# A change to a kernel

A Trainium2 kernel in Tile. Each change is traced through the code before it is run; then its result is given, and at the end why.

## The inputs

From the reference program:

~~~python
D_MODEL = 1024
BATCH = 1
SEQ = 1024
DEPTH = 1
A_HEADS = 4
A_QK_DIM = 64
A_V_DIM = 2 * A_QK_DIM
A_WIDTH = A_HEADS * A_V_DIM
B_PAIRS = ((128, 1), (512, 4), (2048, 16))
B_GROUPS = len(B_PAIRS)
B_HEADS = 4
B_HEAD_DIM = 128
B_WIDTH = B_HEADS * B_HEAD_DIM
B_BLOCK = 128
Q_BLOCK = 128
A_Q_COLS = A_HEADS * 2 * A_QK_DIM
A_K_COLS = A_HEADS * 2 * A_QK_DIM
A_V_COLS = A_HEADS * A_V_DIM
B_COLS = B_GROUPS * B_WIDTH
GATE_COLS = 2 * D_MODEL
IN_COLS = A_Q_COLS + A_K_COLS + A_V_COLS + 3 * B_COLS + GATE_COLS
D_FF = 2816
CONV_WIDTH = 3
ROPE_THETA = 10000.0
NORM_EPS = 1e-6
kernel_name = "hybrid_diffattn_dilated_convglu"
_drawn_inputs = setup_inputs
def setup_inputs(seed: int = 0) -> dict:
    key = jax.random.key(seed)
    ks = jax.random.split(key, 20)
    f32 = jnp.float32
    def nrm(k, shape, scale):
        return jax.random.normal(k, shape, f32) * scale
    def gain(k, shape):
        return 1.0 + 0.05 * jax.random.normal(k, shape, f32)
    x = jax.random.normal(ks[0], (BATCH, SEQ, D_MODEL), f32)
    offset = jax.random.randint(ks[1], (BATCH, 1), 0, 1024, dtype=jnp.int32)
    positions = (offset + jnp.arange(SEQ, dtype=jnp.int32)[None, :]).astype(jnp.int32)
    return {
        "x": x,
        "positions": positions,
        "pre_mix_g": gain(ks[2], (DEPTH, D_MODEL)),
        "w_in": nrm(ks[3], (DEPTH, D_MODEL, IN_COLS), D_MODEL ** -0.5),
        "diff_lambda": nrm(ks[4], (DEPTH, 4, A_QK_DIM), 0.1),
        "diff_head_g": gain(ks[5], (DEPTH, A_V_DIM)),
        "w_a_out": nrm(ks[6], (DEPTH, A_WIDTH, D_MODEL), A_WIDTH ** -0.5),
        "w_b_out": nrm(ks[7], (DEPTH, B_WIDTH, D_MODEL), B_WIDTH ** -0.5),
        "w_mix_out": nrm(ks[8], (DEPTH, D_MODEL, D_MODEL), D_MODEL ** -0.5),
        "post_mix_g": gain(ks[9], (DEPTH, D_MODEL)),
        "pre_ffn_g": gain(ks[10], (DEPTH, D_MODEL)),
        "w_up": nrm(ks[11], (DEPTH, D_MODEL, 2 * D_FF), D_MODEL ** -0.5),
        "conv_w": nrm(ks[12], (DEPTH, CONV_WIDTH, 2 * D_FF), CONV_WIDTH ** -0.5),
        "conv_b": nrm(ks[13], (DEPTH, 2 * D_FF), 0.01),
        "w_down": nrm(ks[14], (DEPTH, D_FF, D_MODEL), D_FF ** -0.5),
        "post_ffn_g": gain(ks[15], (DEPTH, D_MODEL)),
    }
def setup_inputs(seed=0):
    import zlib
    import numpy as np
    out = dict(_drawn_inputs(seed))
    spreads = {}
    factors = {'diff_lambda': 23.854, 'conv_b': 6.946}
    for name, (base, spread) in spreads.items():
        noise = np.random.default_rng([zlib.crc32(name.encode()), seed]).standard_normal(out[name].shape)
        drawn = base * np.exp(spread * noise) if base else spread * noise
        out[name] = __import__('jax').numpy.asarray(drawn.astype(out[name].dtype))
    for name, factor in factors.items():
        out[name] = (out[name] * factor).astype(out[name].dtype)
    return out
~~~

## The kernel

This version passes the check below. Parts that the changes do not touch are left out, as marked.

~~~python
import functools
import itertools
import math
from contextlib import ExitStack
import numpy as np
import concourse.bacc as bacc
import concourse.bass as bass
import concourse.tile as tile
from concourse import mybir
from concourse._compat import with_exitstack
from concourse.bass_utils import run_bass_kernel_spmd
from concourse.masks import make_identity
F32 = mybir.dt.float32
F32R = mybir.dt.float32r
I32 = mybir.dt.int32
AF = mybir.ActivationFunctionType
ALU = mybir.AluOpType
AX = mybir.AxisListType
PSUM = bass.MemoryType.PSUM
DRAM = bass.MemoryType.DRAM
P = 128
S = 1024
D = 1024
KC = D // P
AH, QK = 4, 64
BG, BH = 3, 4
DIL = (1, 4, 8)
FF = 2816
NF = FF // P
EPS = 1e-6
THETA = 10000.0
LAM_INIT = 0.8 - 0.6 * math.exp(0.0)
MAGIC = 12582912.0
C1 = 6.28125
C2 = 0.00193023681640625
C3 = 2 * math.pi - C1 - C2
NEG = -1.0e30
FULL = 3
NH = NF // 2
AHEAD, T1_AT, LAST = 4, 5, 7
MIX_UNITS = {3: (0,), 4: (1,), 5: (2, 4), 6: (3, 5), 7: (6, 7)}
START_GATES, A_FILLS, B_GATES = 2, ("pggg", "pvgg", "wpgg", "PVg"), 3
SLOTS = 18
LEFT_PAD = 32
FIRST_GATES = (0, 1, 2)
RSQRT_MAGIC = float(0x5F3759DF)
QA, KA, VA, QB, KB, VB, GT = 0, 512, 1024, 1536, 3072, 4608, 6144
def plan():
    order = [("t", GT + i * P) for i in FIRST_GATES]
    for pair in range(2):
        for h in (2 * pair, 2 * pair + 1):
            order += [("t", QA + h * P), ("t", KA + h * P)]
            if h % 2 == 0:
                order += [("v", VA + pair * 256, i) for i in range(2)]
    for pair in range(2):
        for g in range(BG):
            order += [("v", VB + g * 512 + pair * 256, i) for i in range(2)]
            for h in (2 * pair, 2 * pair + 1):
                order += [("t", QB + g * 512 + h * P), ("t", KB + g * 512 + h * P)]
    order += [("t", GT + i * P) for i in range(2 * KC) if i not in FIRST_GATES]
    return order
class Joined:
    def __init__(self, tiles):
        self.tiles = tiles
    def __getitem__(self, at):
        rows, cols = at
        n = cols.start // 512
        return self.tiles[n][rows, cols.start - n * 512 : cols.stop - n * 512]
@with_exitstack
def trunk(ctx: ExitStack, tc: tile.TileContext, a, out):
    nc = tc.nc
    dma = nc.sync.dma_start
    def open_pool(stack, name, bufs=1, side="left", **kw):
        if "space" not in kw:
            kw.update(side=side, reuse_waits="tile")
        return stack.enter_context(tc.tile_pool(name=name, bufs=bufs, **kw))
    edge = open_pool(ctx, "edge", side="right").tile([P, 24], F32, name="edge")
    cols, gpre, rstd = (edge[:, i * 8 : (i + 1) * 8] for i in range(3))
    const = open_pool(ctx, "const")
    tiny = open_pool(ctx, "tiny", bufs=4)
    wpool = open_pool(ctx, "wpool")
    dram = open_pool(ctx, "dram", space=DRAM)
    acc = open_pool(ctx, "acc", bufs=3, space=PSUM)
    pt = open_pool(ctx, "pt", bufs=2, space=PSUM)
    def psum(dt=F32, pool=acc, tag="acc"):
        return pool.tile([P, 512], dt, tag=tag, name=tag)
    raws_in = []
    def slot_w(pool=None, bufs=6):
        return [(pool or wpool).tile([P, 512], F32R, tag=t, name=n, bufs=bufs) for t, n in (("wh", "whi"), ("wl", "wlo"))]
    def load_raw(src):
        raw = raws_in[-1].tile([P, 512], F32, tag="raw", name="raw")
        dma(raw, src)
        return raw
    def load_unit(src, pool=None, tag="w", bufs=3, scale=None):
        if pool:
            hi, lo = (pool.tile([P, 1024], F32R, tag=t, name=n, bufs=bufs) for t, n in zip(tag, ("whi", "wlo")))
        else:
            hi, lo = (Joined(t) for t in zip(*(slot_w() for _ in range(2))))
        for sl in halves():
            raw = load_raw(src[:, sl])
            if scale is None:
                split(hi[:, sl], lo[:, sl], raw)
            else:
                nc.scalar.activation(hi[:, sl], raw, AF.Copy, scale=scale)
                nc.vector.scalar_tensor_tensor(lo[:, sl], raw, scale, hi[:, sl].bitcast(F32), op0=ALU.mult, op1=ALU.subtract)
        return hi, lo
    def sub(eng, lo, src, hi):
        eng.tensor_tensor(lo, src, hi.bitcast(F32), op=ALU.subtract)
    def split(hi, lo, src, eng=None):
        nc.scalar.activation(hi, src, AF.Copy)
        sub(eng or nc.vector, lo, src, hi)
    def mm3(o, sh, sl, mh, ml, first, last):
        nc.tensor.matmul(o, sh, mh, start=first, stop=False)
        nc.tensor.matmul(o, sl, mh, start=False, stop=False)
        nc.tensor.matmul(o, sh, ml, start=False, stop=last)
    def rsqrt(ss, n, pool, tag, eps=EPS):
        width = ss.shape[-1]
        v, y, w = (pool.tile([P, width], F32, tag=tag + c, name=tag + c) for c in "vyw")
        if isinstance(eps, float):
            nc.vector.tensor_scalar(v, ss, 1.0 / n, eps, op0=ALU.mult, op1=ALU.add)
        else:
            nc.vector.scalar_tensor_tensor(v, ss, 1.0 / n, eps, op0=ALU.mult, op1=ALU.add)
        nc.vector.tensor_scalar(y.bitcast(I32), v.bitcast(I32), -0.5, RSQRT_MAGIC, op0=ALU.mult, op1=ALU.add)
        f = 1.0
        for _ in range(3):
            if width == 1:
                nc.vector.tensor_scalar(w, y, y, v, op0=ALU.mult, op1=ALU.mult)
                nc.vector.tensor_scalar(y, w, -3.0 * f * f, y, op0=ALU.add, op1=ALU.mult)
            else:
                nc.vector.tensor_tensor(w, y, y, op=ALU.mult)
                nc.vector.tensor_tensor(w, w, v, op=ALU.mult)
                nc.vector.scalar_tensor_tensor(y, w, -3.0 * f * f, y, op0=ALU.add, op1=ALU.mult)
            f = -2.0 * f * f * f
        nc.vector.tensor_scalar(y, y, 1.0 / f, None, op0=ALU.mult)
        return y
    def halves():
        return [slice(i * 512, (i + 1) * 512) for i in range(2)]
    ident = const.tile([P, P], F32, name="ident")
    make_identity(nc, ident)
    ones = const.tile([P, LEFT_PAD], F32, name="ones")
    nc.vector.memset(ones, 1.0)
    half_pi = cols[:, 1:2]
    dma(gpre, a["pre_mix_g"])
    ghead = const.tile([P, 1], F32, name="ghead")
    tab_d = dram.tile([3, P, S], F32, name="tab_d")
    oa_d = dram.tile([AH, P, S], F32, name="oa_d")
    ob_d = dram.tile([BH, P, S], F32, name="ob_d")
    og_d = dram.tile([BH, BG, P, S], F32, name="og_d")
    st_d = dram.tile([BH, BG, 2, S], F32, name="st_d")
    e_d = dram.tile([BH, BG, S], F32, name="e_d")
    v_d = dram.tile([4, S, 256], F32, name="v_d")
    gt_d = dram.tile([2 * KC, P, S], F32, name="gt_d")
    x2_d = dram.tile([S, D], F32, name="x2_d")
    c_d = dram.tile([NF, P, S], F32, name="c_d")
    w_in, order = a["w_in"], plan()
    where = {k: i for i, k in enumerate(order)}
    xs = ExitStack()
    xg = open_pool(xs, "xg")
    xh = xg.tile([P, KC, S], F32R, name="xh")
    xl = xg.tile([P, KC, S], F32R, name="xl")
    def proj_t(col, evacuate):
        wh, wl = load_unit(w_in[where[("t", col)]])
        for half, sl in enumerate(halves()):
            ps = psum()
            for k in range(KC):
                w = slice(k * P, (k + 1) * P)
                mm3(ps, wh[:, w], wl[:, w], xh[:, k, sl], xl[:, k, sl], k == 0, k == KC - 1)
                if k == KC - 1:
                    evacuate(half, sl, ps)
                if k % 2:
                    yield 0.5
    def put_gate(i, sl, ps):
        t = rt.tile([P, 512], F32, tag="t2", name="gate")
        nc.vector.tensor_tensor(t, ps, rstd_row[:, sl], op=ALU.mult)
        nc.scalar.dma_start(gt_d[i][:, sl], t)
    def gate(i):
        return proj_t(GT + i * P, lambda half, sl, ps: put_gate(i, sl, ps))
    due, clock = [], [0]
    def later(n, fn):
        due.append((clock[0] + n, fn))
        due.sort(key=lambda d: d[0])
    def jobs(todo, weight=lambda i: 1):
        for i, fn in enumerate(todo):
            with tc.high_priority(offset=30):
                fn()
            clock[0] += 1
            n = sum(t <= clock[0] for t, _ in due)
            yield weight(i) / (n + 1)
            for _ in range(n):
                with tc.high_priority(offset=30):
                    due.pop(0)[1]()
                yield weight(i) / (n + 1)
    def rest_due(weight):
        n = len(due)
        while due:
            with tc.high_priority(offset=30):
                due.pop(0)[1]()
            yield weight / n
    def interleave(steps, weight, *fills):
        size = sum(n for _, n in fills)
        fill = itertools.chain(*(f for f, _ in fills))
        done = past = 0
        for w in steps:
            past += w
            while done * weight < size * past:
                piece = next(fill, None)
                if piece is None:
                    break
                done += piece
        for _ in fill:
            pass
    attn = ExitStack()
    rt = open_pool(attn, "rt", side="right", bufs=2)
    raws_in.append(rt)
    ps_s = open_pool(attn, "ps_s", bufs=2, space=PSUM)
    ps_o = open_pool(attn, "ps_o", space=PSUM)
    tabs = open_pool(attn, "tabs", side="right")
    rstd_row = tabs.tile([P, S], F32, name="rstd_row")
    slots = open_pool(attn, "slots", side="right")
    st_a = ExitStack()
    def slot(name, shape=(P, S), dt=F32R):
        return slots.tile(list(shape), dt, tag="slot", name=name, bufs=SLOTS)
    def new_tabs():
        return [tabs.tile([P, S], F32, tag=t, name=t) for t in ("cos", "sin")]
    def tables(sin, cos, tmp):
        pos = tmp.tile([P, S], I32, tag="kk", name="pos")
        ang = tmp.tile([P, S], F32, tag="ang", name="ang")
        kk = tmp.tile([P, S], F32, tag="kk", name="kk")
        dma(pos, a["positions"].partition_broadcast(P))
        nc.vector.tensor_copy(ang, pos)
        nc.vector.tensor_scalar(ang, ang, cols[:, 0:1], None, op0=ALU.mult)
        for dst, off in ((sin, 0.0), (cos, 0.25)):
# ... lines 233 to 241 left out
    def load_tabs(first, n):
        cos, sin = new_tabs()
        for q in range(P // n):
            to = slice(q * n, (q + 1) * n)
            dma(cos[to], tab_d[0][first : first + n])
            dma(sin[to], tab_d[1 if q % 2 else 2][first : first + n])
        return cos, sin
    nlam = const.tile([P, 1], F32, name="nlam")
    with ExitStack() as st0:
        prep = open_pool(st0, "prep")
        ssx = prep.tile([P, 8], F32, name="ssx")
        raws = [prep.tile([P, 1024], F32, tag=f"raw{n}", name="raw") for n in range(len(FIRST_GATES))]
        first = [[Joined(t) for t in zip(*(slot_w() for _ in range(2)))] for _ in FIRST_GATES]
        xts = {}
        def load_first(c0, c1):
            for n, i in enumerate(FIRST_GATES):
                dma(raws[n][:, c0:c1], w_in[where[("t", GT + i * P)]][:, c0:c1])
        def split_first(c0, c1):
            for n in range(len(FIRST_GATES)):
                split(*(t[:, c0:c1] for t in first[n]), raws[n][:, c0:c1], nc.gpsimd if n == 1 else None)
        def load_x(k, parts=1):
            xts[k] = prep.tile([P, S], F32, tag="xt", name="xt", bufs=3)
            for n in range(parts):
                sl = slice(n * S // parts, (n + 1) * S // parts)
                dma(xts[k][:, sl], a["xT"][k][:, sl])
        def split_x(k, parts=1):
            for n in range(parts):
                sl = slice(n * S // parts, (n + 1) * S // parts)
                nc.scalar.activation(xh[:, k, sl], xts[k][:, sl], AF.Copy, scale=gpre[:, k : k + 1])
                nc.vector.scalar_tensor_tensor(xl[:, k, sl], xts[k][:, sl], gpre[:, k : k + 1], xh[:, k, sl].bitcast(F32),
                                               op0=ALU.mult, op1=ALU.subtract)
        zeros = prep.tile([P, 256], F32, tag="kk", name="zeros")
# ... lines 274 to 298 left out
        for n, i in enumerate(FIRST_GATES):
            t = prep.tile([P, S], F32, tag=f"raw{n}", name="gate")
# ... lines 301 to 303 left out
        for m in range(8):
            t = prep.tile([P, D], F32, tag="xt", name="xn", bufs=3)
            dma(t, a["x"][m * P : (m + 1) * P, :])
            sq = prep.tile([P, D], F32, tag="kk", name="sq")
# ... lines 308 to 312 left out
        tab = [prep.tile([P, S], F32, tag="xt", name=n, bufs=3) for n in ("sin", "cos")]
        tables(*tab, prep)
        neg = prep.tile([P, S], F32, tag="xt", name="neg", bufs=3)
# ... lines 316 to 323 left out
        for t, to in zip((tab[1], tab[0], neg), tab_d):
            dma(to, t)
        cos_a, sin_a = load_tabs(64, 32)
        lv = prep.tile([P, 4 * QK], F32, name="lv")
        dma(lv, a["diff_lambda"].partition_broadcast(P))
        lp = prep.tile([P, 2, QK], F32, name="lp")
        lv4 = lv.rearrange("p (a b d) -> p a b d", a=2, b=2)
        nc.vector.tensor_tensor(lp, lv4[:, :, 0, :], lv4[:, :, 1, :], op=ALU.mult)
        ls = prep.tile([P, 2], F32, name="ls")
        nc.vector.tensor_reduce(ls, lp, axis=AX.X, op=ALU.add)
        le = prep.tile([P, 2], F32, name="le")
# ... lines 335 to 337 left out
    def rotated(ps, cos, sin, sl, quarter):
        t1 = rt.tile([P, 512], F32, tag="t1", name="t1")
        t2 = rt.tile([P, 512], F32, tag="t2", name="t2")
        for q in range(P // quarter):
            src, dst = slice((q ^ 1) * quarter, ((q ^ 1) + 1) * quarter), slice(q * quarter, (q + 1) * quarter)
            nc.scalar.activation(t1[dst], ps[src], AF.Copy)
        nc.vector.tensor_tensor(t2, ps, cos[:, sl], op=ALU.mult)
        nc.vector.tensor_tensor(t1, t1, sin[:, sl], op=ALU.mult)
        nc.vector.tensor_tensor(t2, t2, t1, op=ALU.add)
        return t2
    def v_tiles(i):
        return [slot(t, (P, 4, 256)) for t in ("vh", "vl")]
    def proj_v(col, res, wk=None, via=None, dil=1, ms=range(8)):
        us = [load_unit(w_in[where[("v", col, i)]]) for i in range(2)]
        for m in ms:
            ps = psum()[:, :256]
            tk = slice(m * P, (m + 1) * P)
            for k in range(KC):
                wh, wl = us[k // 4]
                w = slice((k % 4) * 256, (k % 4 + 1) * 256)
                nc.tensor.matmul(ps, xh[:, k, tk], wh[:, w], start=k == 0, stop=False)
                nc.tensor.matmul(ps, xl[:, k, tk], wh[:, w], start=False, stop=False)
                nc.tensor.matmul(ps, xh[:, k, tk], wl[:, w], start=False, stop=k == KC - 1)
                if k == KC // 2 - 1:
                    yield 0.5
            r = rstd[:, m : m + 1]
            if via is None:
                if m % 4 == 0:
                    res.append(v_tiles(m // 4))
                h, l = (t[:, m % 4] for t in res[-1])
                nc.scalar.activation(h, ps, AF.Copy, scale=r)
                nc.vector.scalar_tensor_tensor(l, ps, r, h.bitcast(F32), op0=ALU.mult, op1=ALU.subtract)
            else:
                if m % 2 == 0:
                    vr = wk.tile([P, 2, 256], F32, tag="vraw", name="vraw", bufs=2)
                nc.scalar.activation(vr[:, m % 2], ps, AF.Copy, scale=r)
                if m % 2:
                    nc.scalar.dma_start(via.rearrange("(m p) c -> p m c", p=P)[:, m - 1 : m + 1], vr)
            yield 0.5
        if via is not None:
            n = S // dil // P
            src = via.rearrange("(ih p r) c -> p r ih c", r=dil, ih=n)
            for i in range(2):
                v = slot("vperm", (P, 4 // n, n, 256), F32)
                for ih in range(n):
                    dma(v[:, :, ih], src[:, i * 4 // n : (i + 1) * 4 // n, ih])
                h, l = v_tiles(i)
                split(h, l, v.rearrange("p r ih c -> p (r ih) c"))
                res.append((h, l))
    def turned(blocks, pool, bufs):
        ps = psum(F32, pt, "pt")
        for n, t in enumerate(blocks):
            nc.tensor.transpose(ps[:, n * P : (n + 1) * P], t, ident)
        w = len(blocks) * P
        o = pool.tile([P, 2, 512], F32R, tag="pt", name="pt", bufs=bufs)
        split(o[:, 0, :w], o[:, 1, :w], ps[:, :w])
        return o[:, :, :w].rearrange("p t (n q) -> p t n q", q=P)
    def pv(o, vs, uses, hh, first, last):
        c = slice(hh * P, (hh + 1) * P)
        for n, (b, q0, q1, t) in enumerate(uses):
            nc.tensor.matmul(o[:, :, q0 : q1 + 1], vs[b // 4][0][:, b % 4, c], t, start=first and n == 0, stop=False)
        for n, (b, q0, q1, t) in enumerate(reversed(uses), 1):
            nc.tensor.matmul(o[:, 0, q0 : q1 + 1], vs[b // 4][1][:, b % 4, c], t[:, 0], start=False,
                             stop=last and n == len(uses))
    wk_a = open_pool(st_a, "work_a", side="right")
    mask_a = wk_a.tile([P, 512], F32, name="mask_a")
    nc.gpsimd.memset(mask_a, 0.0)
    nc.gpsimd.affine_select(out=mask_a[:, 512 - P :], in_=mask_a[:, 512 - P :], compare_op=ALU.is_ge, fill=NEG, base=0,
                            pattern=[[-1, P]], channel_multiplier=1)
    u, v = slice(0, 64), slice(64, 128)
    def proj_a(h, res):
        q0, q1, k0, k1, l0, l1 = (slot(n) for n in ("q0", "q1", "k0", "k1", "l0", "l1"))
        res += [q0, q1, k0, k1, l0, l1]
        def put_q(half, sl, ps):
            t = rotated(ps, cos_a, sin_a, sl, 32)
            nc.scalar.activation(q0[u, sl], t[u], AF.Copy)
            nc.scalar.activation(q1[v, sl], t[v], AF.Copy)
            nc.vector.tensor_tensor(q0[v, sl], t[u], q0[u, sl].bitcast(F32), op=ALU.subtract)
            nc.vector.tensor_tensor(q1[u, sl], t[v], q1[v, sl].bitcast(F32), op=ALU.subtract)
        def put_k(half, sl, ps):
            t = rotated(ps, cos_a, sin_a, sl, 32)
            for part, kk in ((u, k0), (v, k1)):
                nc.scalar.activation(kk[u, sl], t[part], AF.Copy)
                nc.scalar.activation(kk[v, sl], t[part], AF.Copy)
            for part, kk, ll in ((u, k0, l0), (v, k1, l1)):
                for to in (u, v):
                    nc.vector.tensor_tensor(ll[to, sl], t[part], kk[part, sl].bitcast(F32), op=ALU.subtract)
        yield from proj_t(QA + h * P, put_q)
        yield from proj_t(KA + h * P, put_k)
    def attend_a(h, i, ops, vs, out_sb, pair):
        q0, q1, k0, k1, l0, l1 = ops
        scale = QK ** -0.5
        if i // 4 not in out_sb:
            out_sb[i // 4] = (wk_a.tile([P, 512], F32, tag="osb", name="osb", bufs=2),
                              tiny.tile([P, 4], F32, tag="eps4", name="eps4", bufs=2))
        osb, eps4 = out_sb[i // 4]
        qs = slice(i * P, (i + 1) * P)
        w = (i + 1) * P
        chunks = [(c, min(w, c + 512)) for c in range(0, w, 512)]
        mx = tiny.tile([P, 2, 2], F32, tag="mx", name="mx")
        sc = []
        for c, (qq, kk, ll) in enumerate(((q0, k0, l0), (q1, k1, l1))):
            s_sb = wk_a.tile([P, S], F32, tag="s", name="s", bufs=4)
            sc.append(s_sb)
            for n, (c0, c1) in enumerate(chunks):
                ps = psum(F32, ps_s, "s")[:, : c1 - c0]
                nc.tensor.matmul(ps, qq[:, qs], kk[:, c0:c1], start=True, stop=False)
                nc.tensor.matmul(ps, qq[:, qs], ll[:, c0:c1], start=False, stop=True)
                mask = mask_a[:, 512 - (c1 - c0) :] if c1 == w else mask_a[:, 0:1].to_broadcast([P, 512])
                nc.vector.tensor_tensor_reduce(
                    out=s_sb[:, c0:c1], in0=ps, in1=mask, scale=1.0, scalar=-3.0e38,
                    op0=ALU.add, op1=ALU.max, accum_out=mx[:, c, n : n + 1])
        if len(chunks) == 2:
            nc.vector.tensor_tensor(mx[:, :, 0], mx[:, :, 0], mx[:, :, 1], op=ALU.max)
        negm = tiny.tile([P, 2], F32, tag="negm", name="negm")
        nc.vector.tensor_scalar(negm, mx[:, :, 0], -scale, None, op0=ALU.mult)
        den = tiny.tile([P, 2], F32, tag="den", name="den")
        for c in range(2):
            nc.scalar.activation(sc[c][:, :w], sc[c][:, :w], AF.Exp, bias=negm[:, c : c + 1], scale=scale,
                                 accum_out=den[:, c : c + 1])
        rc = tiny.tile([P, 1], F32, tag="rc", name="rc")
        nc.vector.reciprocal(rc, den[:, 1:2])
        ratio = tiny.tile([P, 1], F32, tag="ratio", name="ratio")
        nc.vector.scalar_tensor_tensor(ratio, rc, den[:, 0:1], nlam, op0=ALU.mult, op1=ALU.mult)
        nc.vector.scalar_tensor_tensor(sc[0][:, :w], sc[1][:, :w], ratio, sc[0][:, :w], op0=ALU.mult, op1=ALU.add)
        nc.vector.scalar_tensor_tensor(eps4[:, i % 4 : i % 4 + 1], den[:, 0:1], EPS, den[:, 0:1], op0=ALU.mult, op1=ALU.mult)
        pair.append(sc[0])
        if i % 2 == 0:
            return
        two, po, ts = list(pair), [], {}
        pair.clear()
        groups = [[(b, n) for b in (2 * g, 2 * g + 1) for n in range(2) if b < i or n] for g in range((i + 1) // 2)]
        def turn(g):
            t = turned([two[n][:, b * P : (b + 1) * P] for b, n in groups[g]], wk_a, 3)
            for b in {b for b, _ in groups[g]}:
                at = [x for x, (bb, _) in enumerate(groups[g]) if bb == b]
                ts[b] = t[:, :, at[0] : at[-1] + 1]
        def add(b):
            if b == 0:
                po.append(psum(F32, ps_o, "o").rearrange("p (t n q) -> p t n q", n=2, t=2))
            uses = [(b, 0, 1, ts[b])] + ([(i, 1, 1, ts[i])] if b == i - 1 else [])
            pv(po[0], vs, uses, h % 2, b == 0, b == i - 1)
            if b == i - 1:
                o = osb[:, (i % 4 - 1) * P : (i % 4 + 1) * P].rearrange("p (n q) -> p n q", n=2)
                nc.scalar.activation(o, po[0][:, 0], AF.Copy)
                nc.vector.tensor_tensor(o, po[0][:, 1], o, op=ALU.add)
                if i % 4 == 1:
                    head_norm(h, i // 4, osb, eps4)
        def do(*todo):
            def fn():
                for f, x in todo:
                    f(x)
            return fn
        n = len(groups)
        later(1, do(*[(turn, g) for g in range(min(n, 2))]))
        if n > 2:
            later(1, do((turn, 2)))
            later(1, do((add, 0)))
        if n > 3:
            later(1, do((add, 1), (turn, 3)))
        for b in range({1: 0, 2: 0, 3: 1, 4: 2}[n], i):
            later(2, do((add, b)))
    def head_norm(h, half, osb, eps4):
        sq = rt.tile([P, 512], F32, tag="t1", name="sq")
        nc.scalar.activation(sq, osb, AF.Square)
        cols = slice(half * 512, (half + 1) * 512)
        spread = []
        def sums():
            ps = psum(F32, ps_o, "o")
            for b in range(4):
                c, o = slice(b * P, (b + 1) * P), ps[:, b : b + 1]
                nc.tensor.matmul(o, sq[:, c], ones[:, 0:1], start=True, stop=True)
            r = rsqrt(ps[:, :4], P, tiny, "rh", eps4)
            spread.append(rt.tile([P, 4, P], F32, tag="t2", name="spread"))
            nc.vector.tensor_copy(spread[0], r.unsqueeze(2).to_broadcast([P, 4, P]))
        def norm():
            rr = psum(F32, pt, "pt")
            for b in range(4):
                nc.tensor.transpose(rr[:, b * P : (b + 1) * P], spread[0][:, b], ident)
            nc.vector.tensor_tensor(osb, rr, osb, op=ALU.mult)
            dma(oa_d[h][:, cols], osb)
        later(1, sums)
        later(3, norm)
    free_gates = [i for i in range(2 * KC) if i not in FIRST_GATES]
    def gates(n):
        todo = [free_gates.pop(0) for _ in range(n)]
        return itertools.chain(*(gate(i) for i in todo)), 4 * n
    def run(gen):
        for _ in gen:
            pass
    tabs_b, wk_b = [], []
    def proj_b(g, h, res):
        dil = DIL[g]
        qh, ql, kh, kl = (slot(n) for n in ("qh", "ql", "kh", "kl"))
        res += [qh, ql, kh, kl]
        n = 512 // dil
        def put(hi, lo):
            def evacuate(half, sl, ps):
                t = rotated(ps, *tabs_b, sl, 64).rearrange("p (i r) -> p r i", r=dil)
                o, l = (t_.rearrange("p (r i) -> p r i", r=dil)[:, :, half * n : (half + 1) * n] for t_ in (hi, lo))
                nc.scalar.activation(o, t, AF.Copy)
                nc.vector.tensor_tensor(l, t, o.bitcast(F32), op=ALU.subtract)
            return evacuate
        yield from proj_t(QB + g * 512 + h * P, put(qh, ql))
        yield from proj_t(KB + g * 512 + h * P, put(kh, kl))
    steps = [(pair, g, h) for pair in range(2) for g in range(BG) for h in (2 * pair, 2 * pair + 1)]
    ops_b = {s: [] for s in steps}
    vs_b = {s[:2]: [] for s in steps}
    def values_of(pair, g):
        col = VB + g * 512 + pair * 256
        if g == 0:
            return proj_v(col, vs_b[pair, g])
        return proj_v(col, vs_b[pair, g], wk_b[0], v_d[pair * 2 + g - 1], DIL[g])
    def a_weight(i):
        return i + 5 if i % 2 else i + 1
    with st_a:
        ops = [[] for _ in range(AH)]
        vs = [[] for _ in range(AH // 2)]
        run(gates(START_GATES)[0])
        run(proj_v(VA, vs[0]))
        run(proj_a(0, ops[0]))
        for h in range(AH):
            out_sb, pair = {}, []
            todo = [functools.partial(attend_a, h, i, ops[h], vs[h // 2], out_sb, pair) for i in (6, 7, 4, 5, 2, 3, 0, 1)]
            kinds = {
                "p": lambda: (proj_a(h + 1, ops[h + 1]), 8),
                "v": lambda: (proj_v(VA + 256, vs[1], ms=range(4)), 4),
                "w": lambda: (proj_v(VA + 256, vs[1], ms=range(4, 8)), 4),
                "g": lambda: gates(1),
                "P": lambda: (proj_b(0, 0, ops_b[steps[0]]), 8),
                "V": lambda: (values_of(0, 0), 8),
            }
            if h + 1 == AH:
                tabs_b += load_tabs(0, 64)
            fills = [kinds[c]() for c in A_FILLS[h]]
            if h + 1 < AH:
                interleave(jobs(todo, a_weight), 52, *fills)
            else:
                interleave(itertools.chain(jobs(todo, a_weight), rest_due(12)), 64, *fills)
    st_b = ExitStack()
    wk_b.append(open_pool(st_b, "work_b", side="right"))
    mask_b = wk_b[0].tile([P, 2 * P], F32, name="mask_b")
    nc.gpsimd.memset(mask_b, 0.0)
    nc.gpsimd.affine_select(out=mask_b[:, :P], in_=mask_b[:, :P], compare_op=ALU.is_ge, fill=NEG, base=0,
                            pattern=[[1, P]], channel_multiplier=-1)
    nc.gpsimd.affine_select(out=mask_b[:, P:], in_=mask_b[:, P:], compare_op=ALU.is_ge, fill=NEG, base=0,
                            pattern=[[-1, P]], channel_multiplier=1)
    mask_2 = wk_b[0].tile([P, P], F32, name="mask_2")
    nc.gpsimd.tensor_copy(mask_2, mask_b[:, P:])
    for n in range(2):
        t = mask_2.rearrange("p (k r) -> p r k", r=2)[:, n]
        nc.vector.tensor_scalar(t, t, cols[:, 2 + n : 3 + n], None, op0=ALU.add)
    def attend_b(g, h, jj, ops, vs, sbs):
        qh, ql, kh, kl = ops
        scale = P ** -0.5
        if jj == 0:
            sbs.append(wk_b[0].tile([P, S], F32, tag="osb", name="osb", bufs=1))
            sbs.append(tiny.tile([P, 2, 8], F32, tag="stat", name="stat", bufs=3))
        osb, stat = sbs
        spans = []
        at = 0
        for j in (2 * jj, 2 * jj + 1):
            prev = (g == 0 and j > 0) or (g == 1 and j % 2 == 1)
            kb = [j - 1, j] if prev else [j]
            spans.append((j, kb, at))
            at += len(kb) * P
        ps = psum(F32, ps_s, "s")
        for j, kb, a0 in spans:
            w, k = slice(a0, a0 + len(kb) * P), slice(kb[0] * P, (j + 1) * P)
            qs = slice(j * P, (j + 1) * P)
            mm3(ps[:, w], qh[:, qs], ql[:, qs], kh[:, k], kl[:, k], True, True)
        s_sb = wk_b[0].tile([P, 512], F32, tag="bs", name="bs", bufs=2)
        mx = tiny.tile([P, 2], F32, tag="bmx", name="bmx")
        for j, kb, a0 in spans:
            w = slice(a0, a0 + len(kb) * P)
            mask = mask_2 if g == 2 else mask_b[:, (2 - len(kb)) * P :]
            nc.vector.tensor_tensor_reduce(out=s_sb[:, w], in0=ps[:, w], in1=mask, scale=1.0, scalar=-3.0e38,
                                           op0=ALU.add, op1=ALU.max, accum_out=mx[:, j % 2 : j % 2 + 1])
        at = [j % 2 * 4 + jj if g == 1 else j for j in (2 * jj, 2 * jj + 1)]
        nc.vector.tensor_scalar(stat[:, 0, at[0] : at[1] + 1 : at[1] - at[0]], mx, -scale, None, op0=ALU.mult)
        for j, kb, a0 in spans:
            w = slice(a0, a0 + len(kb) * P)
            nc.scalar.activation(s_sb[:, w], s_sb[:, w], AF.Exp, bias=stat[:, 0, at[j % 2] : at[j % 2] + 1], scale=scale,
                                 accum_out=stat[:, 1, at[j % 2] : at[j % 2] + 1])
        blocks = sorted(((n, b, a0 + c * P) for n, (j, kb, a0) in enumerate(spans) for c, b in enumerate(kb)),
                        key=lambda t: (t[1] != 2 * jj, t[1]))
        blocks = [list(b) for _, b in itertools.groupby(blocks, key=lambda t: t[1])]
        shared = len(blocks[0]) == 2
        uses = []
        def turn():
            t = turned([s_sb[:, c : c + P] for bs in blocks for _, _, c in bs], wk_b[0], 2)
            n = 0
            for bs in blocks:
                uses.append((bs[0][1], bs[0][0], bs[-1][0], t[:, :, n : n + len(bs)]))
                n += len(bs)
        def values():
            po = psum(F32, ps_o, "o").rearrange("p (t j q) -> p t j q", j=2, t=2)
            for us in [uses] if shared else [[us] for us in uses]:
                pv(po, vs, us, h % 2, True, True)
            hi, lo = po[:, 0], po[:, 1]
            if g == 0:
                to = osb[:, 2 * jj * P : 2 * (jj + 1) * P].rearrange("d (j q) -> d j q", j=2)
            elif g == 1:
                to = osb.rearrange("d (j q r) -> d r j q", r=4, j=2)[:, jj]
            else:
                to = osb.rearrange("d (i r) -> d r i", r=8)[:, 2 * jj : 2 * jj + 2]
            nc.scalar.activation(to, hi, AF.Copy)
            nc.vector.tensor_tensor(to, lo, to, op=ALU.add)
            if jj == 3:
                store_b(g, h, osb, stat)
        later(1, turn)
        later(2, values)
    def store_b(g, h, osb, stat):
        dma(og_d[h, g], osb)
        to = st_d[h, g]
        if g == 2:
            for i in range(2):
                dma(to[i].rearrange("(i r) -> i r", r=8), stat[:, i])
        else:
            later(1, lambda: put_stats(g, to, stat))
    def put_stats(g, to, stat):
        n = 16 if g == 0 else 4
        ps = psum(F32, pt, "pt")[:n]
        rows = rt.tile([P, 512], F32, tag="t1", name="rows")[:n]
        if g == 0:
            nc.tensor.transpose(ps[:, :P], stat.rearrange("p a j -> p (a j)"), ident)
            nc.scalar.activation(rows[:, :P], ps[:, :P], AF.Copy)
            dma(to.rearrange("a (j p) -> (a j) p", p=P), rows[:, :P])
        else:
            for r in range(4):
                nc.tensor.transpose(ps[:, r * P : (r + 1) * P], stat.rearrange("p a (ih r) -> p r (a ih)", r=4)[:, r], ident)
            nc.scalar.activation(rows.rearrange("q (p r) -> q r p", r=4), ps.rearrange("q (r p) -> q r p", r=4), AF.Copy)
            dma(to.rearrange("a (ih t) -> (a ih) t", ih=2), rows)
    def merge(h, to=None):
        got = {}
        def load_stats():
            r = got["r"] = tiny.tile([P, BG, 2, 8], F32, tag="mr", name="mr", bufs=2)
            dma(r, st_d[h].rearrange("g a (p c) -> p g a c", c=8))
        def weigh():
            r = got["r"]
            nm, den = r[:, :, 0], r[:, :, 1]
            m = tiny.tile([P, 8], F32, tag="mm", name="mm", bufs=2)
            nc.vector.tensor_tensor(m, nm[:, 0], nm[:, 1], op=ALU.min)
            nc.vector.tensor_tensor(m, m, nm[:, 2], op=ALU.min)
            e = tiny.tile([P, BG, 8], F32, tag="me", name="me", bufs=2)
            for g in range(BG):
                nc.vector.tensor_tensor(e[:, g], m, nm[:, g], op=ALU.subtract)
            nc.scalar.activation(e, e, AF.Exp)
            f = tiny.tile([P, BG, 8], F32, tag="mf", name="mf", bufs=2)
            nc.vector.tensor_tensor(f, e, den, op=ALU.mult)
            nc.vector.tensor_tensor(m, f[:, 0], f[:, 1], op=ALU.add)
            nc.vector.tensor_tensor(m, m, f[:, 2], op=ALU.add)
            nc.vector.reciprocal(m, m)
            for g in range(BG):
                nc.vector.tensor_tensor(e[:, g], e[:, g], m, op=ALU.mult)
            dma(e_d[h].rearrange("g (p c) -> p g c", c=8), e)
        def load(half):
            sl = halves()[half]
            wt = wk_b[0].tile([P, BG, 512], F32, tag="mw", name="mw", bufs=1)
            for g in range(BG):
                dma(wt[:, g], e_d[h, g, sl].partition_broadcast(P))
            og = wk_b[0].tile([P, BG, 512], F32, tag="og", name="og", bufs=1)
            dma(og, og_d[h].rearrange("g p s -> p g s")[:, :, sl])
            got[half] = wt, og
        def add(half):
            sl = halves()[half]
            wt, og = got.pop(half)
            nc.vector.tensor_tensor(og, og, wt, op=ALU.mult)
            nc.vector.tensor_tensor(og[:, 0], og[:, 0], og[:, 1], op=ALU.add)
            nc.vector.tensor_tensor(og[:, 0], og[:, 0], og[:, 2], op=ALU.add)
            if to is not None:
                split(to[0][h][:, sl], to[1][h][:, sl], og[:, 0])
            else:
                dma(ob_d[h][:, sl], og[:, 0])
        def both():
            add(0)
            load(1)
        return list(zip((0, 1, 2, 4, 6), (load_stats, weigh, lambda: load(0), both, lambda: add(1))))
    def load_o(o, src, h, n=None):
        t = slot("ot", dt=F32)
        dma(t, src[h])
        if n is None:
            return lambda: split(o[0][h], o[1][h], t)
        later(n, lambda: split(o[0][h], o[1][h], t))
    for n, (pair, g, h) in enumerate(steps[:-1]):
        todo = [functools.partial(attend_b, g, h, jj, ops_b[pair, g, h], vs_b[pair, g], sbs) for sbs in [[]] for jj in range(4)]
        nxt = steps[n + 1]
        fills = [(proj_b(nxt[1], nxt[2], ops_b[nxt]), 8)]
        if h % 2 == 0 and n + 2 < len(steps):
            ahead = values_of(*steps[n + 2][:2])
            fills.append((itertools.islice(ahead, 8), 4))
        elif h % 2:
            fills.append((ahead, 4))
        interleave(jobs(todo), 4, *fills)
        if pair == 1 and g < 2 and h == 2:
            for i, fn in merge(g):
                later(i, fn)
    pair, g, h = steps[-1]
    oa = [[slot(n) for _ in range(AH)] for n in ("oah", "oal")]
    load_o(oa, oa_d, 0, 1)
    load_o(oa, oa_d, 1, 1)
    later(1, lambda: load_o(oa, oa_d, 2, 2))
    later(2, lambda: load_o(oa, oa_d, 3, 2))
    ob = []
    for i, fn in merge(2, ob):
        later(i + 1, fn)
    todo = [functools.partial(attend_b, g, h, jj, ops_b[pair, g, h], vs_b[pair, g], sbs) for sbs in [[]] for jj in range(4)]
    interleave(jobs(todo), 4, gates(B_GATES))
    xs.close()
    st_o = ExitStack()
    st2 = ExitStack()
    ym = open_pool(st2, "ym")
    ya = [ym.tile([P, S], F32, tag=f"y{d}", name=f"ya{d}") for d in range(KC)]
    mid_b = open_pool(st_o, "mid_b")
    ob += [[mid_b.tile([P, S], F32R, tag=f"{n}{h}", name=n) for h in range(BH)] for n in ("obh", "obl")]
    def branch(w_out, o, first, gate_tile, get_psum, scale=None):
        gts = []
        for d2 in range(KC // 2):
# ... lines 756 to 773 left out
    for i, fn in merge(BH - 1, ob):
        later(2 * i + 3, fn)
    for d, half, sl, ps, gt in branch(a["w_a_out"], oa, 0, lambda: slot("gl", dt=F32), psum, ghead):
        nc.vector.tensor_tensor(ya[d][:, sl], ps, gt[:, sl], op=ALU.mult)
        clock[0] += 1
# ... lines 779 to 788 left out
    mh = mixp.tile([P, KC, S], F32R, name="mh")
    ml = mixp.tile([P, KC, S], F32R, name="ml")
    uf = open_pool(st_x, "uf", side="right")
    psums = itertools.cycle([lambda: psum(), lambda: psum(F32, acc2, "acc2")])
    def any_psum():
        return next(psums)()
    with st2:
        wm = open_pool(st2, "wm", side="right")
        us = [None] * 8
        with st_o:
            gp = open_pool(st_o, "gates_b", side="right")
            def gate_tile():
                return gp.tile([P, S], F32, tag="gl", name="gl", bufs=4)
# ... lines 802 to 809 left out
        gpost = res.tile([P, D], F32, name="gpost", bufs=1)
        dma(gpost, a["post_mix_g"].partition_broadcast(P))
        gpre2 = res.tile([P, D], F32, name="gpre2", bufs=1)
        dma(gpre2, a["pre_ffn_g"].partition_broadcast(P))
        turn_h2 = []
        def turn_rows(tk, hn):
            for q in range(2):
                pst = psum(F32, pt, "pt")
                for b in range(4):
                    c = (q * 4 + b) * P
                    nc.tensor.transpose(pst[:, b * P : (b + 1) * P], hn[:, c : c + P], ident)
                o, l = (t[:, q * 4 : q * 4 + 4, tk] for t in (mh, ml))
                split(o, l, pst.rearrange("p (b q) -> p b q", b=4))
        def mix_row(ps, m, half, ks):
            tk = slice(m * P, (m + 1) * P)
            for k in ks:
                wh, wl = us[half * 4 + k // 2]
                w = slice((k % 2) * 512, (k % 2 + 1) * 512)
                nc.tensor.matmul(ps, mh[:, k, tk], wh[:, w], start=k == 0, stop=False)
                nc.tensor.matmul(ps, ml[:, k, tk], wh[:, w], start=False, stop=False)
                nc.tensor.matmul(ps, mh[:, k, tk], wl[:, w], start=False, stop=k == KC - 1)
# ... lines 831 to 833 left out
        for m in range(8):
            tk = slice(m * P, (m + 1) * P)
            x2 = res.tile([P, D], F32, tag="x2", name="x2")
            dma(x2, a["x"][tk, :])
            hn = res.tile([P, D], F32, tag="hn", name="hn", bufs=3)
            sm = tiny.tile([P, 2], F32, tag="sm", name="sm")
# ... lines 840 to 851 left out
            ss = tiny.tile([P, 1], F32, tag="ss1", name="ss1")
# ... lines 853 to 858 left out
            s2 = tiny.tile([P, 1], F32, tag="ss1", name="ss2")
# ... lines 860 to 863 left out
        cw = uf.tile([P, 2 * NF + 4, 4], F32, name="cw")
        dma(cw[:, : 2 * NF], a["conv"])
        def new_u(pool=uf):
            u = pool.tile([P, 2 + S + 30], F32, tag="u", name="u", bufs=2)
            nc.gpsimd.memset(u[:, 0:2], 0.0)
            return u[:, : 2 + S]
        def up(f, part):
            wh, wl = load_unit(a["w_up"][2 * f + part])
            uu = new_u()
            for half, sl in enumerate(halves()):
                ps = any_psum()
                for k in range(KC):
                    w = slice(k * P, (k + 1) * P)
                    mm3(ps, wh[:, w], wl[:, w], mh[:, k, sl], ml[:, k, sl], k == 0, k == KC - 1)
                nc.scalar.activation(uu[:, 2 + half * 512 : 2 + (half + 1) * 512], ps, AF.Copy)
                yield uu
# ... lines 880 to 888 left out
    def gated(f, us):
        cs = []
        for part, u in enumerate(us):
            col = f + part * NF
            c = cv.tile([P, S], F32, tag="c", name="c", bufs=3)
            nc.scalar.activation(c, u[:, 2:], AF.Identity, scale=cw[:, col, 2:3], bias=cw[:, col, 3:4])
            nc.vector.scalar_tensor_tensor(c, u[:, 1 : 1 + S], cw[:, col, 1:2], c, op0=ALU.mult, op1=ALU.add)
            nc.vector.scalar_tensor_tensor(c, u[:, 0:S], cw[:, col, 0:1], c, op0=ALU.mult, op1=ALU.add)
            cs.append(c)
        nc.scalar.activation(cs[0], cs[0], AF.Gelu_apprx_tanh)
        nc.vector.tensor_tensor(cs[0], cs[0], cs[1], op=ALU.mult)
        dma(c_d[f], cs[0])
    pieces = []
    def full(f):
        us = []
        for part in range(2):
            for uu in first_ups[part] if f == 0 else up(f, part):
                for _ in range(min(len(pieces), 3)):
                    pieces.pop(0)()
            us.append(uu)
        gated(f, us)
    b11, b12, b21, b22 = ([t[:, k, t_] for t in (mh, ml)] for k in ks for t_ in ts)
    tt = {}
    def new_sum(name, x, ys, eng=None):
        t = tt[name] = sums.tile([P, 4, 512], F32, tag=name, name=name)
        f = lambda v: v.bitcast(F32)
        if isinstance(ys, list):
            d = sums.tile([P, 4, 512], F32, tag="d", name="d")
            (eng or nc.vector).tensor_tensor(t, f(x[0]), f(ys[0]), op=ALU.subtract)
            nc.gpsimd.tensor_tensor(d, f(x[1]), f(ys[1]), op=ALU.subtract)
            nc.vector.tensor_tensor(t, t, d, op=ALU.add)
        else:
            nc.vector.tensor_tensor(t, f(x[0]), ys, op=ALU.subtract)
            nc.vector.tensor_tensor(t, t, f(x[1]), op=ALU.add)
    def split_sum(name, to=None):
        to = to or [xw.tile([P, 4, 512], F32R, tag=name + p, name=name + p) for p in "hl"]
        pieces.extend(functools.partial(split, *(t[:, k] for t in to), tt[name][:, k]) for k in range(4))
        return to
# ... lines 927 to 943 left out
    def weights(f):
        a11, a12, a21, a22 = (load_raw(a["w_up"][2 * f + part][:, sl]) for part in range(2) for sl in halves())
        ws = {}
        def put(name, src):
            ws[name] = slot_w(wb if len(ws) % 2 else None)
            split(*ws[name], src)
        def combined(name, x, y, op):
            t = mid.tile([P, 512], F32, tag="s", name=name, bufs=4)
            nc.vector.tensor_tensor(t, x, y, op=op)
            return t
# ... lines 954 to 963 left out
    def seven(f, ws, early=()):
        us = [new_u(uf if f % 2 else mid) for _ in range(2)]
        c11, c12, c21, c22 = (u[:, 2 + h * 512 : 2 + (h + 1) * 512] for u in us for h in range(2))
        ops = dict(p1=("a11", b11), p6=("s2", t2), p2=("a12", b21), p7=("s3", t3), p5=("s1", t1), p4=("a22", t4), p3=("s4", b22))
        got = {}
        def made(p):
            if p not in got:
                w, x = ops[p]
                got[p] = any_psum()
                for k in range(4):
                    c = slice(k * P, (k + 1) * P)
                    mm3(got[p], ws[w][0][:, c], ws[w][1][:, c], x[0][:, k], x[1][:, k], k == 0, k == 3)
            return got[p]
        def plus(to, p, x):
            nc.vector.tensor_tensor(to, made(p), x, op=ALU.add)
# ... lines 979 to 989 left out
    def g_at(i, j, f):
        return c_d[j * NH + f][:, halves()[i]]
    def w_at(j, k, f):
        return a["w_down"][j * NH + f][:, halves()[k]]
    operands = {}
    def put(step, *srcs):
        operands[step] = []
        for src in srcs:
            operands[step].append(next(places)())
            split(*operands[step][-1], src)
    places = iter([lambda: slot_w(early, 2), slot_w] * 2 + [slot_w] * 4)
    ws = weights(FULL)
    for f in range(FULL, NF):
# ... lines 1003 to 1013 left out
    def row(name, stack, side):
        pool = open_pool(stack, name, side=side)
        return [pool.tile([P, 512], F32, tag=f"{name}{f}", name=name) for f in range(NH)]
# ... lines 1017 to 1021 left out
    gpost2 = yp.tile([P, D], F32, name="gpost2")
    ys = [yp.tile([P, D], F32, tag=f"y{m}", name="y") for m in range(8)]
    bv = row("bv", st_bv, "left")
    def around():
        for n in itertools.count():
            yield (lambda: slot_w(dw, 5)) if n % 11 < 5 else slot_w
    places = around()
    order = ("p1", "p5", "p6", "p7", "p3", "p2", "p4")
    steps = [(p, f) for p in order for f in range(NH)]
    raw_of = {}
    def tt(o, x, y, op=ALU.subtract):
        nc.vector.tensor_tensor(o, x, y, op=op)
# ... lines 1034 to 1079 left out
    def product(n, m):
        p, f = steps[n]
        (gh, gl), (wh, wl) = operands[n]
        tk = slice(m * P, (m + 1) * P)
        nc.tensor.matmul(banks[m], gh[:, tk], wh, start=f == 0, stop=False)
        nc.tensor.matmul(banks[m], gl[:, tk], wh, start=False, stop=False)
        nc.tensor.matmul(banks[m], gh[:, tk], wl, start=False, stop=f == NH - 1)
# ... lines 1087 to 1104 left out
    def sum_squares(y, to):
        sq = norms.tile([P, 512], F32, tag="sq", name="sq", bufs=2)
        nc.scalar.activation(sq, y, AF.Square, accum_out=to)
    def load_x2(r):
        x2 = norms.tile([P, D], F32, tag="x2", name="x2", bufs=3)
        dma(x2, x2_d[r * P : (r + 1) * P, :])
        return x2
    r4 = []
    def norm_first():
        tt(s4[:, 0], s4[:, 0], s4[:, 1], ALU.add)
        r4.append(rsqrt(s4[:, 0], D, norms, "r4"))
    def finish(m):
        x2 = load_x2(m)
        nc.vector.tensor_tensor(ys[m], ys[m], gpost2, op=ALU.mult)
        nc.vector.scalar_tensor_tensor(x2, ys[m], r4[0][:, m : m + 1], x2, op0=ALU.mult, op1=ALU.add)
        dma(out[m * P : (m + 1) * P, :], x2)
    sums = [tiny.tile([P, 2], F32, tag="sm", name="sd") for _ in range(4)]
    prepared = loaded = 0
    def reach(n, upto, fn):
        while n < min(upto, len(steps)):
            fn(n)
            n += 1
        return n
    for n, (p, f) in enumerate(steps):
# ... lines 1129 to 1135 left out
        if last and f == NH - 3:
# ... lines 1137 to 1140 left out
            def wider():
                for n in range(16):
                    yield (lambda: slot_w(more, 5)) if n % 3 == 0 and n < 15 else next(old)
                yield from old
            places = wider()
        with tc.high_priority(offset=60 if n == 0 else 0):
            prepared = reach(prepared, n + (6 if n == 0 else 5) + (2 * (f - NH + 4) if last else 6 if p == "p4" else 0), prepare)
        if p == "p2" and f == 0:
            st_az.close()
            norms = open_pool(ctx, "norms", side="right")
            s4 = norms.tile([P, 2, 4], F32, name="s4")
# ... lines 1152 to 1169 left out
    for m in range(4):
# ... lines 1171 to 1178 left out
        ss = tiny.tile([P, 1], F32, tag="ss1", name="ss1")
# ... lines 1180 to 1184 left out
def units(w, rows, cols):
    return np.ascontiguousarray(w.reshape(rows, P, cols).transpose(1, 0, 2)).reshape(P, rows * cols)
# ... lines 1187 to 1221 left out
def kernel(**inputs):
    arrays = layout(inputs)
    nc = bacc.Bacc("TRN2", target_bir_lowering=False, num_devices=1, dynamic_dma_scratch_size=1024)
    args = {k: nc.dram_tensor(f"in_{k}", v.shape, mybir.dt.from_np(v.dtype), kind="ExternalInput").ap()
            for k, v in arrays.items()}
    out = nc.dram_tensor("out_0", (S, D), F32, kind="ExternalOutput").ap()
    with tile.TileContext(nc, schedule_with_timeline_sim=True) as tc:
        trunk(tc, args, out)
    r = run_bass_kernel_spmd(nc, [{f"in_{k}": v for k, v in arrays.items()}], core_ids=[0])
    return np.asarray(r.results[0]["out_0"]).reshape(1, S, D)
~~~

## The check

Each version is built for the chip and then run in the instruction-level simulator with its race detector on. The run must end, and the outputs must be finite and agree with the reference within bounds. A version can fail by a data race, a semaphore race, a deadlock, NaN or inf, wrong values, a read of memory that it has not written, or a refusal by the build. The simulator fills memory that was never written with NaN and refuses most reads of bytes that still belong to an earlier tile. Tile gives a tile its slot at its first write; tiles of one tag take their slots in the order in which the code first writes them, while other ready work may be reordered; a deadlock over slots is found when the kernel is built.

## Change 1, to the kernel above

~~~diff
--- before.py
+++ after.py
@@ -39,7 +39,7 @@
 NH = NF // 2
 AHEAD, T1_AT, LAST = 4, 5, 7
 MIX_UNITS = {3: (0,), 4: (1,), 5: (2, 4), 6: (3, 5), 7: (6, 7)}
-START_GATES, A_FILLS, B_GATES = 2, ("pggg", "pvgg", "wpgg", "PVg"), 3
+START_GATES, A_FILLS, B_GATES = 2, ("vwgpgg", "pvgg", "wpgg", "PVg"), 3
 SLOTS = 18
 LEFT_PAD = 32
 FIRST_GATES = (0, 1, 2)
@@ -554,15 +554,14 @@
         ops = [[] for _ in range(AH)]
         vs = [[] for _ in range(AH // 2)]
         run(gates(START_GATES)[0])
-        run(proj_v(VA, vs[0]))
         run(proj_a(0, ops[0]))
         for h in range(AH):
             out_sb, pair = {}, []
             todo = [functools.partial(attend_a, h, i, ops[h], vs[h // 2], out_sb, pair) for i in (6, 7, 4, 5, 2, 3, 0, 1)]
             kinds = {
                 "p": lambda: (proj_a(h + 1, ops[h + 1]), 8),
-                "v": lambda: (proj_v(VA + 256, vs[1], ms=range(4)), 4),
-                "w": lambda: (proj_v(VA + 256, vs[1], ms=range(4, 8)), 4),
+                "v": lambda: (proj_v(VA + (h + 1) // 2 * 256, vs[(h + 1) // 2], ms=range(4)), 4),
+                "w": lambda: (proj_v(VA + (h + 1) // 2 * 256, vs[(h + 1) // 2], ms=range(4, 8)), 4),
                 "g": lambda: gates(1),
                 "P": lambda: (proj_b(0, 0, ops_b[steps[0]]), 8),
                 "V": lambda: (values_of(0, 0), 8),
~~~

### Trace

1. Hunks.
   - `A_FILLS[0]` goes from `"pggg"` to `"vwgpgg"`, so head 0 gains two value fills. The PSUM tag `acc`, the weight slots `wh`/`wl` and the `slot` tag are used in a new order.
   - `run(proj_v(VA, vs[0]))` is removed from the code before the head loop. It wrote all eight token blocks of `vs[0]`.
   - `"v"` and `"w"` now use `VA + (h + 1) // 2 * 256` and `vs[(h + 1) // 2]`. This touches column keys and list indices.

2. Indices. For h=0, `(0+1)//2 = 0`, so v and w fill `vs[0]` from column VA. For h=1 (`"pvgg"`) the index is 1, and for h=2 (`"wpgg"`) it is 3//2=1, so `vs[1]` is filled as before. `plan()` holds `("v", VA + pair * 256, i)` for both pairs, so every key exists. The generator arguments are evaluated at `kinds[c]()`, with the current h. This closes.

3. Gates. `free_gates` has 16−3=13 entries. Consumption is 2 at the start, 3+2+2+1 in the A fills and 3 in B, 13 in all. The count is unchanged.

4. Slots up to the end of head 0. Formerly 4 (values) + 6 (operands) + 6 (next operands) = 16 of 18; now 6+4+6=16. There is no growth, so no extra slot wait arises there.

5. Question: is each `vs[0]` block written before `pv` reads it? The reader is `vs[b // 4][0][:, b % 4, c]` in `pv`, called from `add(b)`. The writer is `nc.scalar.activation(h, ps, AF.Copy, scale=r)` in `proj_v`, block m at its second piece (each piece is 0.5). Both are emitted in the order `interleave` and `jobs` give. Fill size is 4+4+4+8+4+4=28 and the weight is 52. A piece is pulled while `done*52 < 28*past`.

6. Weights. `jobs` passes the position from `enumerate(todo)`, not the block number, so `a_weight` gives 1, 6, 3, 8, 5, 10, 7, 12 for blocks 6, 7, 4, 5, 2, 3, 0, 1. The sum is 52, but the first jobs are light.

7. Job 0 (block 6) returns at `if i % 2 == 0`. Past=1, 28*past=28: two pieces, done=1.0, block m=0 written.

8. Job 1 (block 7, four groups) queues four items with `later(1, ...)`: turn 0/1, turn 2, add 0, add 1 with turn 3. It queues add 2 to add 6 with `later(2, ...)`. The clock becomes 2, n=4, and each yield is 6/5=1.2.
   - Past 2.2: 61.6, done 1.5. Turns 0/1 run.
   - Past 3.4: 95.2, done 2.0. Turn 2 runs.
   - Past 4.6: 128.8, done 2.5. Add 0 runs; m=0 is written.
   - Past 5.8: 162.4, done 3.5. Add 1 runs; m=1 is written.
   - Past 7.0: 196, done 4.0. Blocks 0–3 are written and fill `v` is spent.

9. Job 2 (block 4) returns early. The clock becomes 3, n=5, and each yield is 3/6=0.5.
   - Past 7.5: 210 > 208, done 4.5. `w` is halfway through m=4. Add 2 runs; its block is written.
   - Past 8.0: 224 < 234, no pull. Add 3 runs; its block is written.
   - Past 8.5: 238 > 234, done 5.0. m=4 is evacuated and `res.append(v_tiles(m // 4))` makes the second pair. Add 4 runs; its block is written.
   - Past 9.0: 252 < 260, no pull. Add 5 runs now. It reads `vs[1][0][:, 1, c]` and the low part of the same block, which belong to m=5. No instruction emitted so far wrote those columns.
   - Past 9.5: 266 > 260, done 5.5, only half of m=5's sums. Add 6 then reads blocks 6 and, through `(i, 1, 1, ts[i])`, 7. Neither is written.

10. Can scheduling repair this? Tile derives dependencies from the traced access order. A read emitted before the write cannot depend on it; the later m=5 activation instead becomes a write after that read. The list already has its second pair, so Python raises no IndexError. The tile has its slot from the m=4 write, so the matmul goes ahead on columns 256–511 of it while these are unwritten. Formerly the removed `run(proj_v(VA, vs[0]))` emitted all eight blocks first; nothing replaces it.

11. Remaining places. For h=1, `vs[0]` is complete, because `for _ in fill: pass` drains head 0. `vs[1]` is complete after h=2 by the same drain, before head 2's successor reads it; but head 2 itself reads `vs[1]` blocks 4–7 while `w` fills them. `"wpgg"` has size 20 there as before the change, so that schedule is not altered. The new operands keep the same engines and memories, so no legality question arises.

12. Weighing. The fault in step 9 is fixed by Python's trace order and is met on every schedule: the add for block 5, row block 7, head 0. Any NaN in the outputs would follow from that read, so the read of unwritten memory comes first. Forecast: the simulator stops on, or reports, a read of value columns not yet written.

Verdict before the run: it reads memory that it has not written, or goes out of bounds (chance of passing: 4 in 100).

### Result

The version read memory that it had not written, or went out of bounds.

~~~text
RuntimeError: Attempt to read data for sbuf tensor vh_1134 (id: 169) accessed memory that's uninitialized
~~~

## Trying a fix

Steps 8 and 9 found this fault: the message's tensor `vh_1134` is a value tile `vh`, read by `pv` where `w` has not evacuated the block. A repair by head 0's weight must finish 8.0 pieces of `v` and `w` by past 9.5; that weight sets the pace and keeps both fills interleaved.

~~~diff
--- before.py
+++ after.py
@@ -571,5 +571,5 @@
             fills = [kinds[c]() for c in A_FILLS[h]]
             if h + 1 < AH:
-                interleave(jobs(todo, a_weight), 52, *fills)
+                interleave(jobs(todo, a_weight), 52 if h else 32, *fills)
             else:
                 interleave(itertools.chain(jobs(todo, a_weight), rest_due(12)), 64, *fills)
~~~

With size 28 and weight 32, done is at least 4.0 at past 4.6 for add 0, 7.5 at 8.5 for add 4, 8.0 at 9.0 for add 5, and 8.5 at 9.5 for add 6, which also reads block 7. Every value block is then emitted before its reader. Slots stay at 16 of 18. The new risk is denser fills between `sums` and `norm`, where `spread` holds one of two `t2` slots; `norm` needs no further `t2`, so a deadlock looks unlikely. Chance of passing: 88 in 100.

The patched version passed the check.

The run confirms that weight 32 for head 0 is enough in the simulator; the patched version was not run on a chip. It cures the fault and keeps both value fills in head 0. Given up is even spacing: the fills run out in the sixth job. "8.0 pieces" should be 8.0 of `done`, sixteen pieces of 0.5. The named risk is misplaced: between the first `sums` and `norm` of head 0 `done` rises only from 23.5 to 28.0, where weight 52 gives 14.5 to 24.0, so fewer fills lie there, not more. Head 2 under `"wpgg"` has no spare: `done` is just 4.0 at `add(6)`.

## Why change 1 failed

The deciding rule is Tile's own, and the printed code does not state it: Tile orders accesses as traced, so a value write traced later waits for the read and cannot supply it. `run(proj_v(VA, vs[0]))` before the head loop protected these reads. By the code the matmul would take whatever bytes the slot held into head 0's output; no run on a chip is shown.

The trace in hindsight. The forecast was right, by the right cause. Step 9 decided it, and its numbers recount: 252 < 260 and 266 > 260. Steps 5 to 8 also recount: sizes sum to 28, weights to 52, `done` is 4.0 at past 7.0.

Step 10 is false in "the matmul goes ahead on columns 256–511": with h=0, `c` is columns 0–127 of a block, so in block 5 it reads columns 256–383 of its tile. The conclusion stands. The result settles step 10's question whether scheduling repairs the order: it does not. The patched version bears out the pacing arithmetic, since it changes only head 0's weight. No deciding step rested on left-out lines. Step 11 names no second fault.

To carry over. When a producer that ran whole before a loop becomes paced fill work inside it, step the pacing arithmetic through the deferred reads and check that each block's write is emitted before its first read; a dependency tracker cannot supply a write traced later.
